# A change to a kernel

A Trainium2 kernel in Tile for eight cores. Each change is traced through the code before it is run; then its result is given, and at the end why.

## The inputs

From the reference program:

~~~python
D_MODEL = 1024
BATCH = 1
SEQ = 256
DEPTH = 1
SSM_GROUP = 16
N_SSM_GROUPS = 32
SSM_WIDTH = SSM_GROUP * N_SSM_GROUPS
SSM_STATE = 64
DT_MIN = 0.001
DT_MAX = 0.1
N_HEADS = 8
HEAD_DIM = 64
ATTN_WIDTH = N_HEADS * HEAD_DIM
MOBA_BLOCK = 256
MOBA_TOPK = 3
Q_CHUNK = 128
ROPE_THETA = 10000.0
D_FF = 2816
RMS_EPS = 1e-6
NEG_INF = -1e30
IN_WIDTH = SSM_WIDTH + 3 * ATTN_WIDTH + 2 * D_MODEL
kernel_name = "hybrid_s5_moba_macaron_block"
_drawn_inputs = setup_float32
def setup_float32(seed: int = 0) -> dict:
    key = jax.random.key(0)
    ks = iter(jax.random.split(key, 40))
    def nrm(shape, scale):
        return jax.random.normal(next(ks), shape, jnp.float32) * scale
    def gain(shape):
        return 1.0 + nrm(shape, 0.01)
    G, P, Hg = N_SSM_GROUPS, SSM_STATE, SSM_GROUP
    a_im_base = jnp.pi * jnp.arange(P, dtype=jnp.float32)
    return {
        "x": nrm((BATCH, SEQ, D_MODEL), 1.0),
        "ffn1_norm": gain((DEPTH, D_MODEL)),
        "ffn1_w_gate": nrm((DEPTH, D_MODEL, D_FF), D_MODEL ** -0.5),
        "ffn1_w_up": nrm((DEPTH, D_MODEL, D_FF), D_MODEL ** -0.5),
        "ffn1_w_down": nrm((DEPTH, D_FF, D_MODEL), D_FF ** -0.5),
        "mix_norm": gain((DEPTH, D_MODEL)),
        "w_in": nrm((DEPTH, D_MODEL, IN_WIDTH), D_MODEL ** -0.5),
        "ssm_a_re": -0.5 + nrm((DEPTH, G, P), 0.01),
        "ssm_a_im": a_im_base + nrm((DEPTH, G, P), 0.01),
        "ssm_b_re": nrm((DEPTH, G, P, Hg), (2.0 * Hg) ** -0.5),
        "ssm_b_im": nrm((DEPTH, G, P, Hg), (2.0 * Hg) ** -0.5),
        "ssm_c_re": nrm((DEPTH, G, Hg, P), (2.0 * P) ** -0.5),
        "ssm_c_im": nrm((DEPTH, G, Hg, P), (2.0 * P) ** -0.5),
        "ssm_d": nrm((DEPTH, SSM_WIDTH), 1.0),
        "ssm_log_dt": jax.random.uniform(next(ks), (DEPTH, G), jnp.float32, math.log(DT_MIN), math.log(DT_MAX)),
        "glu_w": nrm((DEPTH, SSM_WIDTH, SSM_WIDTH), SSM_WIDTH ** -0.5),
        "glu_b": nrm((DEPTH, SSM_WIDTH), 0.01),
        "w_branch_ssm": nrm((DEPTH, SSM_WIDTH, D_MODEL), SSM_WIDTH ** -0.5),
        "w_branch_attn": nrm((DEPTH, ATTN_WIDTH, D_MODEL), ATTN_WIDTH ** -0.5),
        "w_out": nrm((DEPTH, D_MODEL, D_MODEL), D_MODEL ** -0.5),
        "ffn2_norm": gain((DEPTH, D_MODEL)),
        "ffn2_w_gate": nrm((DEPTH, D_MODEL, D_FF), D_MODEL ** -0.5),
        "ffn2_w_up": nrm((DEPTH, D_MODEL, D_FF), D_MODEL ** -0.5),
        "ffn2_w_down": nrm((DEPTH, D_FF, D_MODEL), D_FF ** -0.5),
        "final_norm": gain((D_MODEL,)),
    }
def setup_float32(seed=0):
    import zlib
    import numpy as np
    out = dict(_drawn_inputs(seed))
    spreads = {}
    factors = {'ffn1_norm': 8.0,
     'mix_norm': 8.0,
     'ssm_a_re': 64.0,
     'ssm_a_im': 41.36,
     'ssm_b_re': 60.816,
     'ssm_b_im': 59.384,
     'ssm_c_re': 59.76,
     'ssm_c_im': 59.6,
     'ssm_log_dt': 43.208,
     'glu_b': 200.0,
     'ffn2_norm': 199.436,
     'final_norm': 184.773}
    for name, (base, spread) in spreads.items():
        noise = np.random.default_rng([zlib.crc32(name.encode()), seed]).standard_normal(out[name].shape)
        drawn = base * np.exp(spread * noise) if base else spread * noise
        out[name] = __import__('jax').numpy.asarray(drawn.astype(out[name].dtype))
    for name, factor in factors.items():
        out[name] = (out[name] * factor).astype(out[name].dtype)
    return out
def setup_inputs():
    return {k: jnp.asarray(v).astype(jnp.bfloat16) for k, v in setup_float32(0).items()}
~~~

## The kernel

This version passes the check below.

~~~python
import math
import ml_dtypes
import numpy as np
import concourse.bass as bass
import concourse.tile as tile
from concourse import mybir
from concourse.libnrt import PhysicalAddress, logical_to_physical_core_id
from concourse.replica_groups import get_dma_mask_from_physical
_N_CORES = 8
ALL = ("core_a", "core_b", "hbm")
BF = mybir.dt.bfloat16
F32 = mybir.dt.float32
AF = mybir.ActivationFunctionType
OP = mybir.AluOpType
AX = mybir.AxisListType
D = 1024
T = 256
KT = 8
FF = 352
NJ = 22
TC = 4
NB = T // TC
EPS = 1e-6
NEG = -1e30
MAGIC = 12582912.0
TWO_PI = 6.2831849
def input_shard_spec():
    col = (None, None, ALL)
    return {
        "ffn1_w_gate": col,
        "ffn1_w_up": col,
        "ffn1_w_down": col,
        "ffn2_w_gate": col,
        "ffn2_w_up": col,
        "ffn2_w_down": col,
        "mix_norm": (None, ALL),
        "ffn2_norm": (None, ALL),
        "final_norm": (ALL,),
        "ssm_a_re": (None, ALL, None),
        "ssm_a_im": (None, ALL, None),
        "ssm_b_re": (None, ALL, None, None),
        "ssm_b_im": (None, ALL, None, None),
        "ssm_c_re": (None, ALL, None, None),
        "ssm_c_im": (None, ALL, None, None),
        "ssm_d": (None, ALL),
        "ssm_log_dt": (None, ALL),
        "w_branch_ssm": col,
        "w_branch_attn": col,
        "w_out": col,
    }
def _rope_tables():
    d = np.arange(32, dtype=np.float64)
    inv = (10000.0 ** (-(2.0 * d) / 64.0)).astype(np.float32)
    pos = np.arange(T, dtype=np.float32)
    ang = (inv[:, None] * pos[None, :]).astype(np.float32)
    c = np.cos(ang)
    s = np.sin(ang)
    cos = np.concatenate([c, c, c, c], 0)
    sin = np.concatenate([-s, s, -s, s], 0)
    cos[:64] *= 0.125
    sin[:64] *= 0.125
    return np.ascontiguousarray(np.concatenate([cos, sin], 1).astype(ml_dtypes.bfloat16))
def kernel(tc, ins, outs):
    nc = tc.nc
    out = outs[0]
    V, S, G, PE, SP = nc.vector, nc.scalar, nc.gpsimd, nc.tensor, nc.sync
    groups = [list(range(8))]
    NK = TC + 1
    with (
        tc.sbuf_pool(name="c", bufs=1) as sb,
        tc.psum_pool(name="ps", bufs=1) as pp,
        tc.manual_schedule(),
    ):
        def sbt(shape, dt, name):
            return sb.tile(shape, dt, name=name)
        def bank(shape, dt, name):
            return pp.tile(shape, dt, name=name, tag="bank", bufs=6)
        def accb(shape, dt, name):
            return pp.tile(shape, dt, name=name, tag="acc", bufs=2)
        def tt(o, a, b, op, e=None):
            return (e or V).tensor_tensor(out=o, in0=a, in1=b, op=op)
        def ts(o, a, s1, op0, s2=None, op1=None, e=None):
            if op1 is None:
                return (e or V).tensor_scalar(out=o, in0=a, scalar1=s1, scalar2=None, op0=op0)
            return (e or V).tensor_scalar(out=o, in0=a, scalar1=s1, scalar2=s2, op0=op0, op1=op1)
        def mm(o, l, r, st, sp):
            return PE.matmul(o, lhsT=l, rhs=r, start=st, stop=sp)
        def after(dma, inst):
            tc.add_manual_dep(dma.ins, inst.ins.name, mybir.DependencyInfo(mybir.DependencyClass.Sync, mybir.DependencyReason.DATA), reason="load order")
        ones = sbt([128, 256], BF, "ones")
        identf = sbt([128, 128], F32, "identf")
        onesf = sbt([128, 128], F32, "onesf")
        ident = sbt([128, 128], BF, "ident")
        ident2f = sbt([128, 128], F32, "ident2f")
        ident4f = sbt([128, 128], F32, "ident4f")
        ident2 = sbt([128, 128], BF, "ident2")
        mask = sbt([128, 128], BF, "mask")
        epsc = sbt([128, 1], F32, "epsc")
        onec = sbt([128, 1], F32, "onec")
        scr = sbt([128, 16], F32, "scr")
        a_in = sbt([128, 2, 2], BF, "a_in")
        b_in = sbt([128, 2, 2, 16], BF, "b_in")
        c_in = sbt([64, 2, 2, 64], BF, "c_in")
        ldt = sbt([128, 2], BF, "ldt")
        d_in = sbt([128, 1], BF, "d_in")
        glub = sbt([128, 4], BF, "glub")
        g1 = sbt([128, KT], BF, "g1")
        gains = sbt([128, 2], BF, "gains")
        fgb = sbt([128, 128], BF, "fgb")
        x_sb = sbt([128, 2, D], BF, "x_sb")
        xo_sb = sbt([128, 2, 128], BF, "xo_sb")
        wg = [sbt([128, KT, FF], BF, f"wg{i}") for i in range(2)]
        wu = [sbt([128, KT, FF], BF, f"wu{i}") for i in range(2)]
        wd = [sbt([128, 11, 256], BF, f"wd{i}") for i in range(2)]
        win = sbt([128, KT, 4, 64], BF, "win")
        wga = sbt([128, KT, 2, 128], BF, "wga")
        glw = sbt([128, 4, 512], BF, "glw")
        wbs = sbt([128, 4, 128], BF, "wbs")
        wba = sbt([128, 4, 128], BF, "wba")
        wo = sbt([128, KT, 128], BF, "wo")
        rope = sbt([128, 2, T], BF, "rope")
        rope_d = nc.inline_tensor(_rope_tables(), name="rope_tab")
        Z = sbt([128, 2, TC, 2, 4, 16], BF, "Z")
        Gk = sbt([128, 2, 2, NK, 4, 16], BF, "Gk")
        sc = sbt([128, 2, 2, NB], F32, "sc")
        scz = sbt([128, 2, 2, NB], F32, "scz")
        SS = sbt([128, 2, 2, NB], BF, "SS")
        kk = sbt([128, NB], F32, "kk")
        kki = sbt([128, NB], mybir.dt.int32, "kki")
        hall = [sbt([128, 11, 2, T], BF, f"hall{i}") for i in range(2)]
        xg1 = sbt([128, KT, T], BF, "xg1")
        ssa_ = sbt([128, T], BF, "ssa")
        ssa = ssa_[0:8]
        yall = sbt([128, 4, T], BF, "yall")
        oall = sbt([128, 4, T], BF, "oall")
        mall = sbt([128, KT, T], BF, "mall")
        xg2 = sbt([128, KT, T], BF, "xg2")
        ssb_ = sbt([128, T], BF, "ssb")
        ssb = ssb_[0:8]
        xf = [sbt([128, KT, 128], BF, f"xf{h}") for h in range(2)]
        sf = [sbt([128, KT], F32, f"sf{h}") for h in range(2)]
        shared = [hall[0], hall[1], xg1, ssa_, yall, oall, mall, xg2, ssb_, xf[0], xf[1], sf[0], sf[1]]
        vw = ins["w_in"][0].rearrange("(p j) c -> p j c", j=KT)
        def load_w(i, nm, a, n):
            src = ins[f"ffn{i+1}_w_{nm}"][0].rearrange("(p j) c -> p j c", j=KT)
            return SP.dma_start(out=(wg if nm == "gate" else wu)[i][:, a:a + n], in_=src[:, a:a + n])
        def load_d(i, Rs=range(8), eng=None):
            vd = ins[f"ffn{i+1}_w_down"][0].rearrange("(R j q e) c -> R q j (e c)", R=8, j=11, q=16)
            return [(eng or SP).dma_start(out=wd[i][16 * R:16 * R + 16], in_=vd[R]) for R in Rs]
        def load_win(s):
            return SP.dma_start(out=win[:, :, (0, 2, 3, 1)[s], :], in_=vw[:, :, bass.ds(pid * 64 + 512 * s, 64)])
        def load_wga(s):
            return SP.dma_start(out=wga[:, :, s, :], in_=vw[:, :, bass.ds(pid * 128 + 2048 + 1024 * s, 128)])
        SP.dma_start(out=x_sb[:, 0, :], in_=ins["x"][0, 0:128, :])
        SP.dma_start(out=x_sb[:, 1, :], in_=ins["x"][0, 128:256, :])
        for a, n in ((0, 1), (1, 1), (2, 2), (4, 2), (6, 2)):
            load_w(0, "gate", a, n)
        for a in range(0, KT, 4):
            load_w(0, "up", a, 4)
        pid = SP.partition_id()
        vx = ins["x"][0].rearrange("(h p) d -> p h d", h=2)
        SP.dma_start(out=xo_sb[:], in_=vx[:, :, bass.ds(pid * 128, 128)])
        load_d(0)
        SP.dma_start(out=rope[:], in_=rope_d[:, :].rearrange("p (s t) -> p s t", s=2))
        for ci_, nm in enumerate(("re", "im")):
            SP.dma_start(out=b_in[:, ci_], in_=ins["ssm_b_" + nm][0].rearrange("a b h -> (a b) h").rearrange("(r q) h -> q r h", r=2))
        V.memset(ones[:], 1.0)
        V.memset(epsc[:], EPS)
        V.memset(onec[:], 1.0)
        V.memset(d_in[:], 0.0)
        G.memset(onesf[:], 1.0)
        G.affine_select(out=identf[:], in_=onesf[:], pattern=[[1, 128]], compare_op=OP.is_equal, fill=0.0, base=0, channel_multiplier=-1)
        G.dma_start(out=g1[:], in_=ins["ffn1_norm"][0].rearrange("(p j) -> p j", j=KT))
        vl = ins["ssm_log_dt"][0].rearrange("(r g) -> g r", g=2)
        for g in range(2):
            (G if g == 0 else S).dma_start(out=ldt[g * 64:(g + 1) * 64, :], in_=vl[g:g + 1, :].broadcast_to([64, 2]))
        for ci_, nm in enumerate(("re", "im")):
            (G if ci_ == 0 else S).dma_start(out=a_in[:, ci_, :], in_=ins["ssm_a_" + nm][0].rearrange("a b -> (a b)").rearrange("(r q) -> q r", r=2))
        nscr = [0]
        def warm_act(func, dep):
            i = nscr[0]
            nscr[0] += 1
            n = dep.shape[0]
            S.activation(out=scr[0:n, i:i + 1], in_=dep, func=func, scale=0.0, bias=onec[0:n, 0:1])
        def warm_pe(n, cols=256, dep=None):
            pw = bank([128, 256], F32, f"pw{nscr[0]}")
            nscr[0] += 1
            for i in range(n):
                mm(pw[:, 0:cols], ones[:, 0:128], (dep if dep is not None else ones[:])[:, 0:cols], True, True)
        V.memset(mask[:], 0.0)
        V.memset(scz[:], 1.0)
        V.memset(scz[:, :, :, 0:1], 0.0)
        V.memset(SS[:, :, :, 0:1], 0.0)
        G.iota(kki[:], pattern=[[1, NB]], base=0, channel_multiplier=0)
        G.affine_select(out=mask[:], in_=mask[:], pattern=[[-1, 128]], compare_op=OP.is_ge, fill=NEG, base=0, channel_multiplier=1)
        G.dma_start(out=gains[:, 0:1], in_=ins["mix_norm"][0].rearrange("(p o) -> p o", o=1))
        G.dma_start(out=d_in[0:64], in_=ins["ssm_d"][0].rearrange("(p o) -> p o", o=1))
        V.memset(Z[:], 0.0)
        V.memset(Gk[:], 0.0)
        V.tensor_copy(out=ident[:], in_=identf[:])
        ts(ident2[:], identf[:], 2.0, OP.mult)
        V.tensor_copy(out=kk[:], in_=kki[:])
        V.memset(ssa_[:].bitcast(F32), 0.0)
        V.memset(ssb_[:].bitcast(F32), 0.0)
        v_sb = sbt([128, 2, 128], BF, "v_sb")
        qr = sbt([128, T], BF, "qr")
        kr = sbt([128, T], BF, "kr")
        V.memset(v_sb[:, :, 64:128], 0.0)
        V.memset(qr[64:128].bitcast(F32), 0.0)
        V.memset(kr[64:128].bitcast(F32), 0.0)
        warm_pe(11)
        NS = 30
        with tc.collective(replica_groups=groups, shared_outs=[t[:] for t in shared], sems=NS) as cc:
            sems = list(cc.sems)
            def bcast(dst, src, pattern, **sizes):
                s = sems.pop(0)
                inc = cc.remote_dma_broadcast_einops(dst, src, remote_sem=s, repeat=pattern, sizes=sizes)
                tr = cc.last_trigger
                cc.wait_inc(s, inc, acquire=[dst])
                return tr
            def spread(dst, src, q, j):
                return bcast(dst, src, "R (q j) f -> S (R q) j f", q=q, j=j)
            def rsq(o, i):
                S.activation(out=o, in_=i, func=AF.Abs_reciprocal_sqrt, scale=1.0 / D, bias=epsc[0:o.shape[0], 0:1])
            def t(name, shape, dt=F32):
                return sbt(shape, dt, "s_" + name)
            ar, ai = a_in[:, 0, :], a_in[:, 1, :]
            dt_, ard, th, rr, th4, den, tmp, tmq, nr = [t(n, [128, 2]) for n in "dt ard th rr th4 den tmp tmq nr".split()]
            frr, fi, fa, fb = [t(n, [128, 2]) for n in "frr fi fa fb".split()]
            mk = t("mk", [128, 2, NK])
            ang, ra, ck = t("ang", [128, 2, 2, NK]), t("ra", [128, 2, 2, NK]), t("ck", [128, 2, 2, NK])
            nck = t("nck", [128, 2, NK])
            bang, rb = t("bang", [128, 2, 2, NB]), t("rb", [128, 2, 2, NB])
            EF = t("EF", [128, 2, 2 * NB], BF)
            bb = t("bb", [128, 2, 2, 16])
            t1, t2 = t("t1", [128, 2, 2, 16]), t("t2", [128, 2, 2, 16])
            q1, q2 = t("q1", [128, 2, 2, TC, 16]), t("q2", [128, 2, 2, TC, 16])
            r1, r2 = t("r1", [128, 2, 2, NK, 16]), t("r2", [128, 2, 2, NK, 16])
            cT, cs = t("cT", [128, 2, 64]), t("cs", [128, 2, 2, 16])
            Kt = t("Kt", [64, TC + 1, 64], BF)
            V.memset(Kt[:, 0], 0.0)
            ZT = t("ZT", [64, 2, TC, 2, 128], BF)
            wsw = sbt([128, KT, 2, 2, 32], BF, "wsw")
            def kb(n):
                return kk[:, 0:n].unsqueeze(1).broadcast_to([128, 2, n])
            def b2(ap, n):
                return ap.unsqueeze(2).broadcast_to([128, 2, n])
            def setup_a():
                tt(th[:], ai, dt_[:], OP.mult, e=G)
                tt(den[:], ar, ar, OP.mult, e=G)
                ts(th[:], th[:], 1.0 / (2.0 * math.pi), OP.mult, e=G)
                tt(tmp[:], ai, ai, OP.mult, e=G)
                ts(rr[:], th[:], MAGIC, OP.add, MAGIC, OP.subtract, e=G)
                tt(den[:], den[:], tmp[:], OP.add, e=G)
                tt(th[:], th[:], rr[:], OP.subtract, e=G)
                pass
            def setup_b():
                tt(ang[:, 1], kb(NK), b2(th[:], NK), OP.mult, e=G)
                ts(th4[:], th[:], float(TC), OP.mult, e=G)
                ts(ang[:, 0], ang[:, 1], 0.25, OP.add, e=G)
                ts(rr[:], th4[:], MAGIC, OP.add, MAGIC, OP.subtract, e=G)
                ts(ra[:], ang[:], MAGIC, OP.add, MAGIC, OP.subtract, e=G)
                tt(th4[:], th4[:], rr[:], OP.subtract, e=G)
                tt(ang[:], ang[:], ra[:], OP.subtract, e=G)
            def setup_b2():
                tt(bang[:, 1], kb(NB), b2(th4[:], NB), OP.mult, e=G)
                ts(bang[:, 0], bang[:, 1], 0.25, OP.add, e=G)
            def setup_cb0():
                for c in range(2):
                    tt(ck[:, c], ck[:, c], mk[:], OP.mult)
                ts(nck[:], ck[:, 1], -1.0, OP.mult)
            def setup_cb():
                ni = ck[:, 1, :, 1]
                ts(gm[:, 0:1], gains[:, 0:1], 0.5, OP.mult)
                ts(nr[:], ck[:, 0, :, 1], 1.0, OP.subtract)
                tt(tmq[:], ni, ai, OP.mult)
                tt(fb[:], ni, ar, OP.mult)
                tt(fa[:], nr[:], ar, OP.mult)
                tt(tmp[:], nr[:], ai, OP.mult)
                tt(fa[:], fa[:], tmq[:], OP.add)
                tt(fb[:], fb[:], tmp[:], OP.subtract)
                tt(frr[:], fa[:], den[:], OP.mult)
                tt(fi[:], fb[:], den[:], OP.mult)
            def b3(ap2):
                return ap2.unsqueeze(2).broadcast_to([128, 2, 16])
            def bk(ap, n):
                return ap.unsqueeze(2).broadcast_to([128, 2, n, 16])
            def kc(ap, n):
                return ap.unsqueeze(3).broadcast_to([128, 2, n, 16])
            PL = [(0, 1, OP.subtract), (1, 0, OP.add)]
            def setup_d():
                for c, (p, q, op) in enumerate(PL):
                    tt(t1[:, c], b3(frr[:]), b_in[:, p], OP.mult)
                    tt(t2[:, c], b3(fi[:]), b_in[:, q], OP.mult)
                for c, (p, q, op) in enumerate(PL):
                    tt(bb[:, c], t1[:, c], t2[:, c], op)
                for c, (p, q, op) in enumerate(PL):
                    tt(q1[:, c], bk(bb[:, p], TC), kc(ck[:, 0, :, 0:TC], TC), OP.mult)
                    tt(q2[:, c], bk(bb[:, q], TC), kc(ck[:, 1, :, 0:TC], TC), OP.mult)
                setup_d2(0)
            def setup_d2(pr, cs_=(0, 1)):
                for c in cs_:
                    p, q, op = PL[c]
                    for hf in range(2):
                        sl = slice(hf * 64, hf * 64 + 64)
                        tt(Z[sl, pr, :, c, 2 * pr + hf, :], q1[sl, c, pr], q2[sl, c, pr], op)
            def setup_c1():
                pc = bank([128, 2, 64], BF, "pc")
                for c in range(2):
                    PE.transpose(pc[:, c, :], c_in[:, c].rearrange("p a b -> p (a b)"), ident[0:64, 0:64])
                for hf in range(2):
                    sl = slice(hf * 64, hf * 64 + 64)
                    pv_ = pc[:].rearrange("p c (r g h) -> p c r g h", r=2, g=2)
                    S.activation(out=cs[sl], in_=pv_[sl, :, :, hf, :], func=AF.Copy)
            def setup_e():
                g0 = None
                for c in range(2):
                    i = tt(r1[:, c], bk(cs[:, 0], NK), kc(ck[:, 0] if c == 0 else nck[:], NK), OP.mult, e=G)
                    g0 = g0 or i
                    tt(r2[:, c], bk(cs[:, 1], NK), kc(ck[:, 1 - c], NK), OP.mult, e=G)
                return g0
            def setup_f(c, e, hfs=range(2)):
                for hf in hfs:
                    sl = slice(hf * 64, hf * 64 + 64)
                    for pr in range(2):
                        tt(Gk[sl, pr, c, :, 2 * pr + hf, :], r1[sl, c, pr], r2[sl, c, pr], OP.subtract, e=e)
            def setup_z(pr):
                pz = bank([128, TC, 128], BF, f"pz{pr}")
                for k in range(TC):
                    PE.transpose(pz[:, k, :], Z[:, pr, k].rearrange("p c a b -> p (c a b)"), ident[:])
                for c in range(2):
                    V.tensor_copy(out=ZT[:, pr, :, c], in_=pz[64 * c:64 * c + 64])
            def setup_k():
                pk = bank([128, TC, 64], F32, "pk")
                for c in range(2):
                    for pr in range(2):
                        zf = Z[:, pr].rearrange("p k c a b -> p (k c a b)")[:, 64 * c:64 * c + 128]
                        mm(pk[:], zf, Gk[:, pr, c, 0:TC].rearrange("p k a b -> p k (a b)"), c + pr == 0, c + pr == 2)
                    if c == 0:
                        mm(pk[:, 0], dI[:], ident[:, 0:64], False, False)
                return pk
            xT = sbt([128, KT, T], BF, "xT")
            ss0 = sbt([128, 2], F32, "ss0")
            junk = sbt([128, D], BF, "junk")
            junk2 = sbt([128, D], BF, "junk2")
            g1f = sbt([128, KT], F32, "g1f")
            gm = sbt([128, 2], F32, "gm")
            V.tensor_copy(out=g1f[:], in_=g1[:])
            dg = sbt([128, 2, 128], F32, "dg")
            perm = sbt([128, 128], BF, "perm")
            inv0 = sbt([128, T], F32, "inv0")
            xoT = sbt([128, T], BF, "xoT")
            S.activation(out=junk[:], in_=x_sb[:, 0, :], func=AF.Square, accum_out=ss0[:, 0:1])
            S.activation(out=dt_[:], in_=ldt[:], func=AF.Exp)
            S.activation(out=junk[:], in_=x_sb[:, 1, :], func=AF.Square, accum_out=ss0[:, 1:2])
            pts = []
            for h in range(2):
                pt = bank([128, KT, 128], BF, f"pt{h}")
                pts.append(pt)
                xv = x_sb[:, h, :].rearrange("p (c j) -> p j c", j=KT)
                for j in range(KT):
                    PE.transpose(pt[:, j, :], xv[:, j, :], ident[:])
            def evac(h, a, n):
                hs = slice(h * 128, (h + 1) * 128)
                tt(xT[:, a:a + n, hs], pts[h][:, a:a + n, :], g1f[:, a:a + n].unsqueeze(2).broadcast_to([128, n, 128]), OP.mult)
            evac(0, 0, 2)
            tt(ard[:], ar, dt_[:], OP.mult)
            tt(mk[:], kb(NK), b2(ard[:], NK), OP.mult)
            S.activation(out=mk[:], in_=mk[:], func=AF.Exp)
            setup_a()
            setup_b()
            setup_b2()
            for b_ in range(4):
                G.tensor_copy(out=perm[:, 32 * b_:32 * b_ + 32], in_=ident[:, 32 * (b_ ^ 1):32 * (b_ ^ 1) + 32])
            for ci_, nm in enumerate(("re", "im")):
                vc = ins["ssm_c_" + nm][0].rearrange("g h p -> (g h) p")
                G.dma_start(out=c_in[:, ci_], in_=vc.unsqueeze(1).broadcast_to([64, 2, 64]))
            for h in range(2):
                G.memset(xf[h][:], 1.0)
                G.memset(sf[h][:], 1.0)
            evac(1, 0, 2)
            evac(0, 2, 3)
            evac(1, 2, 3)
            evac(0, 5, 3)
            rsq(ss0[:], ss0[:])
            for j in range(5, 8):
                S.activation(out=xT[:, j, 128:256], in_=pts[1][:, j, :], func=AF.Copy, scale=g1f[:, j:j + 1])
            warm_act(AF.Silu, ss0[:, 0:1])
            for h in range(2):
                ts(dg[:, h], identf[:], ss0[:, h:h + 1], OP.mult)
            pinv = accb([128, T], F32, "pinv")
            def inv0_step():
                for h in range(2):
                    mm(pinv[:, h * 128:(h + 1) * 128], onesf[:], dg[:, h], True, True)
                V.tensor_copy(out=inv0[:], in_=pinv[:])
            M = [128, 128, 96]
            hl = [None]
            def ffn(i, xin, inv, gorder, hooks):
                if i == 0:
                    pg = [bank([128, T], F32, f"pg{i}{q}") for q in range(3)]
                    pu_ = [bank([128, T], F32, f"pu{i}{q}") for q in range(3)]
                else:
                    pgu = [bank([128, T], F32, f"p{'gu'[w]}{i}{q}") for q in range(3) for w in range(2)]
                    pg, pu_ = pgu[0::2], pgu[1::2]
                HV = ((0, 128), (128, 128))
                gs, us = [[sbt([128, T], BF if i == 1 else F32, f"{n}{i}{q}") for q in range(3)] for n in ("gs", "us")]
                gf = [sbt([128, T], F32, f"gf{i}{q}") for q in range(3)]
                hh = [sbt([128, T], BF, f"hh{i}{q}") for q in range(3)]
                def part(W, P_, q, k0, k1, a=0, n=T):
                    m = M[q]
                    for k in range(k0, k1):
                        mm(P_[q][0:m, a:a + n], W[:, k, 128 * q:128 * q + m], xin[:, k, a:a + n], k == 0, k == KT - 1)
                def f_g(q):
                    m = M[q]
                    tt(gf[q][0:m], pg[q][0:m], inv[0:m], OP.mult)
                    S.activation(out=gs[q][0:m], in_=gf[q][0:m], func=AF.Silu)
                def f_u(q):
                    m = M[q]
                    tt(us[q][0:m], gs[q][0:m], (invb if i == 1 else inv)[0:m], OP.mult)
                def send_h(q, a, n):
                    jj = M[q] // 32
                    tot = 0
                    s_h = None
                    for e in range(2):
                        if e == 0 or q > 0:
                            s_h = sems.pop(0)
                            tot = 0
                        tot += cc.remote_dma_broadcast_einops(hall[i][:, 4 * q:4 * q + jj, e, a:a + n], hh[q][e:M[q]:2, a:a + n], remote_sem=s_h,
                                                              repeat="R (j q) f -> S (R q) j f", sizes=dict(q=16, j=jj))
                        if q > 0:
                            cc.wait_inc(s_h, tot, acquire=[hall[i][:, 4 * q:4 * q + jj, e, a:a + n]])
                    if q == 0:
                        cc.wait_inc(s_h, tot, acquire=[hall[i][:, 4 * q:4 * q + jj, :, a:a + n]])
                def f_h(q, halves=((0, T),)):
                    m = M[q]
                    for a, n in halves:
                        hl[0] = tt(hh[q][0:m, a:a + n], us[q][0:m, a:a + n], pu_[q][0:m, a:a + n], OP.mult)
                        send_h(q, a, n)
                if gorder is None:
                    part(wg[i], pg, 0, 0, 8, 0, 128)
                    part(wu[i], pu_, 0, 0, 8, 0, 128)
                    hooks[0]()
                    part(wg[i], pg, 0, 0, 8, 128, 128)
                    part(wu[i], pu_, 0, 0, 8, 128, 128)
                    f_g(0)
                    tt(us[0][:], pu_[0][:], inv[:], OP.mult)
                    V.tensor_copy(out=invb[:], in_=inv[:])
                    tt(hh[0][:], gs[0][:], us[0][:], OP.mult)
                    send_h(0, 0, T)
                    part(wg[i], pg, 1, 0, 8)
                    f_g(1)
                    part(wu[i], pu_, 1, 0, 8)
                    tt(us[1][:], pu_[1][:], inv[:], OP.mult)
                    tt(hh[1][:], gs[1][:], us[1][:], OP.mult)
                    send_h(1, 0, T)
                    part(wg[i], pg, 2, 0, 8)
                    for h in range(2):
                        tt(gf[2][0:96, HS[h]], pg[2][0:96, HS[h]], inv[0:96, HS[h]], OP.mult)
                        S.activation(out=gs[2][0:96, HS[h]], in_=gf[2][0:96, HS[h]], func=AF.Silu)
                    part(wu[i], pu_, 2, 0, 8)
                    for h in range(2):
                        tt(us[2][0:96, HS[h]], gs[2][0:96, HS[h]], invb[0:96, HS[h]], OP.mult)
                    for h in range(2):
                        tt(hh[2][0:96, HS[h]], us[2][0:96, HS[h]], pu_[2][0:96, HS[h]], OP.mult)
                    send_h(2, 0, T)
                else:
                    for n, (w, q, k0, k1) in enumerate(gorder):
                        part((wg, wu)[w][i], (pg, pu_)[w], q, k0, k1)
                        if n in hooks:
                            hooks[n]()
                    f_g(0)
                    S.activation(out=ck[:], in_=ang[:], func=AF.Sin, scale=TWO_PI)
                    f_g(1)
                    V.reciprocal(den[:], den[:])
                    f_u(0)
                    f_h(0)
                    f_g(2)
                    setup_cb0()
                    f_u(1)
                    ts(rb[:], bang[:], MAGIC, OP.add, MAGIC, OP.subtract)
                    f_h(1)
                    tt(bang[:], bang[:], rb[:], OP.subtract, e=G)
                    f_u(2)
                    setup_cb()
                    f_h(2)
                return hl[0]
            HS = (slice(0, 128), slice(128, 256))
            def emit_x(pd, scale, gcol, dst, ssdst, name, mid=None, warm=0, hook=None, xs_in=None):
                pay = sbt([128, T], BF, name + "pay")
                sq = sbt([128, T], BF, name + "sq")
                xs = xs_in if xs_in is not None else sbt([128, T], F32, name + "xs")
                sqis = []
                def pay_sq(h):
                    ts(pay[:, HS[h]], pd[h][:], gm[:, gcol:gcol + 1], OP.mult)
                    sqis.append(S.activation(out=sq[:, HS[h]], in_=pd[h][:], func=AF.Square, scale=scale))
                    spread(dst[:, :, HS[h]], pay[:, HS[h]], 16, 8)
                ssr = sbt([1, T], BF, name + "ssr")
                ssi = []
                def ss_part(sl):
                    pss = bank([128, sl.stop - sl.start], F32, f"{name}pss{sl.start}")
                    mm(pss[:], ones[:, 0:128], sq[:, sl], True, True)
                    if mid:
                        ssi.append(sqis[1])
                        S.activation(out=ssr[:, sl], in_=pss[0:1], func=AF.Copy)
                    else:
                        ssi.append(V.tensor_copy(out=ssr[:, sl], in_=pss[0:1]))
                def ss_send(sl):
                    bcast(ssdst[:, sl], ssr[:, sl], "R o f -> S (R o) f")
                def xs_copy(h):
                    S.activation(out=xs[:, HS[h]], in_=pd[h][:], func=AF.Copy, scale=scale)
                if mid:
                    pre, post = mid
                    pay_sq(0)
                    pay_sq(1)
                    pre()
                    ss_part(slice(0, T))
                    ss_send(slice(0, T))
                    xs_copy(0)
                    xs_copy(1)
                    post()
                else:
                    pay_sq(0)
                    xs_copy(0)
                    pay_sq(1)
                    xs_copy(1)
                    warm_pe(warm, 128, pay[:])
                    ss_part(HS[0])
                    hook(0)
                    ss_send(HS[0])
                    ss_part(HS[1])
                    ss_send(HS[1])
                return xs, ssi[-1]
            gord = [(0, q, k0, k1) for k0, k1 in ((0, 1), (1, 2), (2, 4), (4, 5)) for q in range(3)]
            gord += [(0, 0, 5, 8), (0, 1, 5, 8), (1, 0, 0, 4), (0, 2, 5, 7), (1, 0, 4, 8), (0, 2, 7, 8), (1, 1, 0, 8), (1, 2, 0, 8)]
            hlast = ffn(0, xT, inv0, gord, {11: inv0_step})
            setup_c1()
            po = bank([128, T], BF, "po")
            for h in range(2):
                PE.transpose(po[:, h * 128:(h + 1) * 128], xo_sb[:, h, :], ident[:])
            S.activation(out=xoT[:], in_=po[:], func=AF.Copy)
            S.activation(out=EF[:], in_=bang[:].rearrange("p a b c -> p a (b c)"), func=AF.Sin, scale=TWO_PI)
            setup_e()
            L = load_win(0)
            after(L, hlast)
            load_win(3)
            setup_d()
            setup_d2(1, (0,))
            setup_f(0, G)
            df = sbt([128, 1], F32, "df")
            S.activation(out=df[:], in_=d_in[:], func=AF.Copy)
            dI = sbt([128, 128], BF, "dI")
            S.activation(out=dI[:], in_=identf[:], func=AF.Copy, scale=df[:, 0:1])
            warm_act(AF.Abs_reciprocal_sqrt, df[:, 0:1])
            pd1 = [accb([128, 128], F32, f"pd1{h}") for h in range(2)]
            def down1(h, cs_):
                for c in cs_:
                    mm(pd1[h][:], wd[0][:, c // 2, (c % 2) * 128:(c % 2) * 128 + 128], hall[0][:, c // 2, c % 2, HS[h]], c == 0, c == NJ - 1)
            warm_pe(2)
            down1(0, range(8))
            down1(1, range(8))
            for h in range(2):
                mm(pd1[h][:], ident2[:], xoT[:, HS[h]], False, False)
            for cs_ in (range(8, 16, 2), range(9, 16, 2), (16, 18, 20), (17, 19, 21)):
                for h in range(2):
                    down1(h, cs_)
            pks = []
            def x1_pre():
                setup_d2(1, (1,))
                setup_f(1, V, (0,))
                setup_f(1, G, (1,))
                setup_z(0)
            def x1_post():
                setup_z(1)
                pks.append(setup_k())
                tt(sc[:], scz[:], mk[:, :, TC:TC + 1].unsqueeze(1).broadcast_to([128, 2, 2, NB]), OP.mult, e=G)
                ts(ident4f[:], identf[:], 4.0, OP.mult, e=G)
            x1s, tr1 = emit_x(pd1, 0.5, 0, xg1, ssa, "x1", (x1_pre, x1_post))
            L = load_win(1)
            after(L, tr1)
            load_win(2)
            load_wga(0)
            SP.dma_start(out=glub[:], in_=ins["glu_b"][0].rearrange("(p j) -> p j", j=4))
            SP.dma_start(out=glw[:], in_=ins["glu_w"][0].rearrange("(p j) c -> p j c", j=4))
            load_wga(1)
            SP.dma_start(out=gains[:, 1:2], in_=ins["ffn2_norm"][0].rearrange("(p o) -> p o", o=1))
            SP.dma_start(out=wbs[:], in_=ins["w_branch_ssm"][0].rearrange("(p j) c -> p j c", j=4))
            SP.dma_start(out=wba[:], in_=ins["w_branch_attn"][0].rearrange("(p j) c -> p j c", j=4))
            pgt = [accb([128, T], F32, f"pgt{w}") for w in range(2)]
            gt = sbt([128, 2, T], F32, "gt")
            sg = sbt([128, 2, T], BF, "sg")
            def gates(w, k0=0, k1=KT):
                for k in range(k0, k1):
                    mm(pgt[w][:], wga[:, k, w, :], xg1[:, k, :], k == 0, k == KT - 1)
            pu = bank([128, T], F32, "pu")
            pinv1 = bank([128, T], F32, "inv1p")
            inv1 = sbt([128, T], F32, "inv1")
            uv_sb = sbt([128, NB, TC], BF, "uv_sb")
            uv2 = uv_sb[:].rearrange("p a b -> p (a b)")
            u_sb = uv_sb[0:64]
            def pu_mm(h, k0, k1):
                for k in range(k0, k1):
                    mm(pu[:, HS[h]], win[:, k, 0:2, :], xg1[:, k, HS[h]], k == 0, k == KT - 1)
            pu_mm(0, 0, 8)
            warm_pe(1)
            mm(pinv1[:], ones[:, 0:128], ssa_[:], True, True)
            rsq(inv1[:], pinv1[:])
            pu_mm(1, 0, 8)
            tt(uv2, pu[:], inv1[:], OP.mult)
            S.activation(out=Kt[:, 1:TC + 1], in_=pks[0][0:64], func=AF.Copy)
            warm_act(AF.Gelu_apprx_tanh, inv1[:, 0:1])
            pV = bank([128, 2, 2, NB], F32, "pV")
            for pr in range(2):
                for c in range(2):
                    for s_ in range(TC):
                        mm(pV[:, c, pr, :], ZT[:, pr, TC - 1 - s_, c, :], u_sb[:, :, s_], s_ == 0, s_ == TC - 1)
            py = bank([128, TC, NB], F32, "py")
            for tI in range(TC):
                for s_ in range(tI + 1):
                    mm(py[:, tI, :], Kt[:, tI - s_:tI - s_ + 2, :].rearrange("p k a -> p (k a)"), u_sb[:, :, s_], tI == 0 and s_ == 0, False)
            pv = bank([128, 2, 64], BF, "pv")
            for h in range(2):
                PE.transpose(pv[:, h, :], uv_sb[64:128].rearrange("p a b -> p (a b)")[:, HS[h]], ident[64:128, 64:128])
            q_sb = sbt([128, T], BF, "q_sb")
            pqk = bank([128, T], F32, "pqk")
            for k in range(KT):
                mm(pqk[:], win[:, k, 2:4, :], xg1[:, k, :], k == 0, k == KT - 1)
            S.activation(out=q_sb[:], in_=pqk[:], func=AF.Copy)
            pqs = bank([128, T], F32, "pqs")
            gates(0, 0, 4)
            mm(pqs[:], perm[:], q_sb[:], True, True)
            gates(0, 4)
            VE = sbt([128, 2, 2 * NB], BF, "VE")
            VF = sbt([128, 2, 2 * NB], BF, "VF")
            pVv = pV[:].rearrange("p c r j -> p c (r j)")
            def bc2(ap):
                return ap.unsqueeze(1).broadcast_to([128, 2, 2 * NB])
            tt(VE[:], pVv, bc2(EF[:, 0]), OP.mult)
            tt(VF[:], pVv, bc2(EF[:, 1]), OP.mult)
            W_ = sbt([128, 2, 2 * NB], BF, "W_")
            tt(W_[:, 0], VE[:, 0], VF[:, 1], OP.add)
            tt(W_[:, 1], VE[:, 1], VF[:, 0], OP.subtract)
            z_ = sbt([128, 2, 2 * NB], BF, "z_")
            V.tensor_tensor_scan(out=z_[:].rearrange("p a b -> p (a b)"), data0=sc[:].rearrange("p a b c -> p (a b c)"),
                                 data1=W_[:].rearrange("p a b -> p (a b)"), initial=0.0, op0=OP.mult, op1=OP.add)
            qa = sbt([128, T], BF, "qa")
            qb = sbt([128, T], BF, "qb")
            rn = sbt([128, 2, T], BF, "rn")
            for s_ in range(2):
                tt(rn[:, s_], rope[:, s_], inv1[:], OP.mult, e=G)
            tt(qa[:], q_sb[:], rn[:, 0], OP.mult, e=G)
            ts(ident2f[:], identf[:], 2.0, OP.mult, e=G)
            ZE = sbt([128, 2, 2 * NB], BF, "ZE")
            ZF = sbt([128, 2, 2 * NB], BF, "ZF")
            tt(ZE[:], z_[:], bc2(EF[:, 0]), OP.mult)
            tt(ZF[:], z_[:], bc2(EF[:, 1]), OP.mult)
            zr = lambda Z_, c: Z_[:, c].rearrange("p (r j) -> p r j", r=2)[:, :, 0:NB - 1]
            tt(SS[:, 0, :, 1:NB], zr(ZE, 0), zr(ZF, 1), OP.subtract)
            tt(SS[:, 1, :, 1:NB], zr(ZF, 0), zr(ZE, 1), OP.add)
            tt(qb[:], pqs[:], rn[:, 1], OP.mult)
            tt(kr[0:64], qa[64:128], qb[64:128], OP.add)
            tt(qr[0:64], qa[0:64], qb[0:64], OP.add)
            V.tensor_copy(out=v_sb[:, :, 0:64], in_=pv[:])
            glubh = sbt([128, 4], F32, "glubh")
            ts(glubh[:], glub[:], 0.5, OP.mult)
            for tI in range(TC):
                for pr in range(2):
                    for c in range(2):
                        mm(py[:, tI, :], Gk[:, pr, c, tI:tI + 2].rearrange("p k a b -> p (k a b)"), SS[:, c, pr, :], False, tI == TC - 1 and pr == 1 and c == 1)
            y_sb = sbt([64, NB, TC], BF, "y_sb")
            gy = S.activation(out=y_sb[:], in_=py[64:128].rearrange("p a b -> p b a"), func=AF.Gelu_apprx_tanh)
            try_ = spread(yall[:], y_sb[:].rearrange("p a b -> p (a b)"), 16, 4)
            L = SP.dma_start(out=wo[:], in_=ins["w_out"][0].rearrange("(p j) c -> p j c", j=KT))
            after(L, gy)
            load_w(1, "gate", 0, 4)
            load_w(1, "gate", 4, 2)
            load_w(1, "gate", 6, 2)
            gates(1, 0, 3)
            P = sbt([128, 2, T], BF, "P")
            nmx = sbt([128, 2], F32, "nmx")
            sm = sbt([128, 2], F32, "sm")
            pSs = [bank([128, T], F32, f"pS{h}") for h in range(2)]
            mm(pSs[0][:, 0:128], qr[:, 0:128], kr[:, 0:128], True, False)
            mm(pSs[0][:, 0:128], ident[:], mask[:], False, True)
            mm(pSs[1][:, 0:128], qr[:, 128:256], kr[:, 0:128], True, True)
            mm(pSs[1][:, 128:256], qr[:, 128:256], kr[:, 128:256], True, False)
            mm(pSs[1][:, 128:256], ident[:], mask[:], False, True)
            gates(1, 3)
            for h in range(2):
                nk = 128 * (h + 1)
                V.tensor_reduce(out=nmx[:, h:h + 1], in_=pSs[h][:, 0:nk], axis=AX.X, op=OP.max, negate=True)
                S.activation(out=P[:, h, 0:nk], in_=pSs[h][:, 0:nk], func=AF.Exp, bias=nmx[:, h:h + 1], accum_out=sm[:, h:h + 1])
            yg = sbt([128, 4, T], BF, "yg")
            tz = sbt([128, 4, T], BF, "tz")
            pzs = []
            def glu_mm(j2, j0=0, j1=4):
                if j0 == 0:
                    pzs.append(bank([128, T], F32, f"pzz{j2}"))
                for j in range(j0, j1):
                    mm(pzs[j2][:], glw[:, j, :].rearrange("p (q c) -> p c q", c=4)[:, j2, :], yall[:, j, :], j == 0, j == 3)
            def tz_(j2):
                S.activation(out=tz[:, j2], in_=pzs[j2][:], func=AF.Tanh, bias=glubh[:, j2:j2 + 1], scale=0.5)
            def yg_(j2):
                return V.scalar_tensor_tensor(out=yg[:, j2], in0=tz[:, j2], scalar=1.0, in1=yall[:, j2], op0=OP.add, op1=OP.mult)
            pT = bank([128, 2, T], BF, "pT")
            PT = sbt([128, 2, T], BF, "PT")
            def nrm(h):
                nk = 128 * (h + 1)
                V.reciprocal(sm[:, h:h + 1], sm[:, h:h + 1])
                ts(P[:, h, 0:nk], P[:, h, 0:nk], sm[:, h:h + 1], OP.mult)
            def trp(h):
                for kt in range(h + 1):
                    PE.transpose(pT[:, kt, HS[h]], P[:, h, kt * 128:(kt + 1) * 128], ident[:])
            po_ = [bank([128, 128], F32, f"po_{h}") for h in range(2)]
            o_sb = sbt([64, T], BF, "o_sb")
            for w in range(2):
                tt(gt[:, w], pgt[w][:], inv1[:], OP.mult)
            nrm(0)
            nrm(1)
            glu_mm(0)
            tz_(0)
            S.activation(out=sg[:, 0], in_=gt[:, 0], func=AF.Tanh, scale=0.5)
            trp(0)
            glu_mm(1)
            tz_(1)
            S.activation(out=sg[:, 1], in_=gt[:, 1], func=AF.Tanh, scale=0.5)
            V.tensor_copy(out=PT[:, 0, HS[0]], in_=pT[:, 0, HS[0]])
            trp(1)
            mm(po_[0][:], v_sb[:, 0], PT[:, 0, HS[0]], True, True)
            gpt = V.tensor_copy(out=PT[:, :, HS[1]], in_=pT[:, :, HS[1]])
            go = ts(o_sb[:, HS[0]], po_[0][0:64], 2.0, OP.mult)
            spread(oall[:, :, HS[0]], o_sb[:, HS[0]], 16, 4)
            glu_mm(2)
            mm(po_[1][:], v_sb[:, 0], PT[:, 0, HS[1]], True, False)
            mm(po_[1][:], v_sb[:, 1], PT[:, 1, HS[1]], False, True)
            go = yg_(0)
            ts(o_sb[:, HS[1]], po_[1][0:64], 2.0, OP.mult)
            spread(oall[:, :, HS[1]], o_sb[:, HS[1]], 16, 4)
            after(load_w(1, "up", 0, 4), go)
            tz_(2)
            yg_(1)
            glu_mm(3)
            for h in range(2):
                S.activation(out=tz[:, 3, HS[h]], in_=pzs[3][:, HS[h]], func=AF.Tanh, bias=glubh[:, 3:4], scale=0.5)
            yg_(2)
            px2 = [accb([128, 128], F32, f"px2{h}") for h in range(2)]
            pa = [bank([128, 128], F32, f"pa{h}") for h in range(2)]
            pb = [bank([128, 128], F32, f"pb{h}") for h in range(2)]
            m1 = sbt([128, T], BF, "m1")
            m2 = sbt([128, T], BF, "m2")
            mg = sbt([128, T], BF, "mg")
            def yg3(h):
                V.scalar_tensor_tensor(out=yg[:, 3, HS[h]], in0=tz[:, 3, HS[h]], scalar=1.0, in1=yall[:, 3, HS[h]], op0=OP.add, op1=OP.mult)
            def pb_mm(h):
                for j in range(4):
                    mm(pb[h][:], wba[:, j, :], oall[:, j, HS[h]], j == 0, j == 3)
            def merge(h):
                V.scalar_tensor_tensor(out=m1[:, HS[h]], in0=sg[:, 0, HS[h]], scalar=1.0, in1=pa[h][:], op0=OP.add, op1=OP.mult)
                V.scalar_tensor_tensor(out=m2[:, HS[h]], in0=sg[:, 1, HS[h]], scalar=1.0, in1=pb[h][:], op0=OP.add, op1=OP.mult)
                r_ = tt(mg[:, HS[h]], m1[:, HS[h]], m2[:, HS[h]], OP.add)
                spread(mall[:, :, HS[h]], mg[:, HS[h]], 16, 8)
                return r_
            yg3(0)
            yg3(1)
            for j in range(3):
                for h in range(2):
                    mm(pa[h][:], wbs[:, j, :], yg[:, j, HS[h]], j == 0, False)
            mm(pa[0][:], wbs[:, 3, :], yg[:, 3, HS[0]], False, True)
            pb_mm(0)
            merge(0)
            warm_act(AF.Abs_reciprocal_sqrt, sg[:, 1, 0:1])
            mm(pa[1][:], wbs[:, 3, :], yg[:, 3, HS[1]], False, True)
            pb_mm(1)
            for h in range(2):
                mm(px2[h][:], ident4f[:], x1s[:, HS[h]], True, False)
            tmg = merge(1)
            after(load_w(1, "up", 4, 2), tmg)
            load_w(1, "up", 6, 2)
            warm_pe(9, 128, dep=mg[:, HS[0]])
            for h in range(2):
                for k in range(KT):
                    mm(px2[h][:], wo[:, k, :], mall[:, k, HS[h]], False, k == KT - 1)
            ts(gm[:, 1:2], gains[:, 1:2], 0.25, OP.mult)
            x2s = sbt([128, T], F32, "x2xs")
            pd2 = [accb([128, 128], F32, f"pd2{h}") for h in range(2)]
            x2hi = sbt([128, 128], BF, "x2hi")
            x2lo = sbt([128, 128], BF, "x2lo")
            def pd2_split():
                V.tensor_copy(out=x2hi[:], in_=x2s[:, HS[1]])
                tt(x2lo[:], x2s[:, HS[1]], x2hi[:], OP.subtract)
            def pd2_res(h):
                if h == 1:
                    mm(pd2[1][:], x2hi[:], ident2[:], False, False)
                    mm(pd2[1][:], x2lo[:], ident2[:], False, False)
                    return
                mm(pd2[h][:], x2s[:, HS[h]], ident2f[:], h == 0, False)
            _, tr2 = emit_x(px2, 0.25, 1, xg2, ssb, "x2", None, 2, pd2_res, x2s)
            pd2_split()
            L = load_d(1)[0]
            after(L, tr2)
            SP.dma_start(out=fgb[:], in_=ins["final_norm"].rearrange("(o p) -> o p", o=1).broadcast_to([128, 128]))
            def inv2_step():
                for h in range(2):
                    mm(p2[h][:], ones[:, 0:128], ssb_[:, HS[h]], True, True)
                    rsq(inv2t[:, HS[h]], p2[h][:])
            p2 = [bank([128, 128], F32, f"inv2p{h}") for h in range(2)]
            inv2t = sbt([128, T], F32, "inv2")
            invb = sbt([128, T], BF, "inv2b")
            ffn(1, xg2, inv2t, None, {0: inv2_step})
            def down2(h, cs_):
                for c in cs_:
                    mm(pd2[h][:], hall[1][:, c // 2, c % 2, HS[h]], wd[1][:, c // 2, (c % 2) * 128:(c % 2) * 128 + 128], h == 1 and c == 0, c == NJ - 1)
            warm_act(AF.Abs_reciprocal_sqrt, inv2t[:, 0:1])
            for cs_ in (range(8), range(8, 16, 2), range(9, 16, 2), (16, 18, 20), (17, 19, 21)):
                for h in range(2):
                    down2(h, cs_)
                if cs_[0] == 8:
                    pd2_res(1)
            pay = sbt([128, T], BF, "x3pay")
            ssl = sbt([128, 2], F32, "ssl")
            sq3 = sbt([128, 128], F32, "x3sq")
            for h in range(2):
                S.activation(out=sq3[:], in_=pd2[h][:], func=AF.Square, scale=0.5, accum_out=ssl[:, h:h + 1])
                V.scalar_tensor_tensor(out=pay[:, HS[h]], in0=pd2[h][:], scalar=0.5, in1=fgb[:], op0=OP.mult, op1=OP.mult)
            fsem = [sems.pop(0) for _ in range(4)]
            for arm in tc.SwitchCoreId([mybir.EngineType.Pool], n=512):
                r = arm.logical % _N_CORES
                first = arm.logical - r
                node = arm.node_id_4
                phys = [logical_to_physical_core_id(first + k, node) for k in range(_N_CORES)]
                dst = PhysicalAddress.from_phys(phys[0], node_id=node)
                masks = [get_dma_mask_from_physical(p_, dst.phys) for p_ in phys]
                total = sum(m.bit_count() for m in masks)
                parts = [(a_, b_) for h in range(2) for a_, b_ in ((sf[h][:, r:r + 1], ssl[:, h:h + 1]), (xf[h][:, r], pay[:, HS[h]]))]
                for k, (a_, b_) in enumerate(parts):
                    cc.remote_dma(a_, b_, remote_sem=fsem[k], pid=dst.pnc, routing_id=dst.rid, dma_engine_mask=masks[r])
                if r == 0:
                    for k in range(4):
                        cc.wait_inc(fsem[k], total, acquire=[(sf, xf)[k % 2][k // 2][:]])
            ss3 = sbt([128, 2], F32, "ss3")
            inv3 = sbt([128, 2], F32, "inv3")
            of = sbt([128, 2, KT, 128], BF, "of")
            for h in range(2):
                S.activation(out=sq3[:, 0:KT], in_=sf[h][:], func=AF.Copy, accum_out=ss3[:, h:h + 1])
                rsq(inv3[:, h:h + 1], ss3[:, h:h + 1])
            for h, cuts in ((0, (0, 4, 8)), (1, (0, 4, 8))):
                for a, b, eng in zip(cuts, cuts[1:], (SP, SP)):
                    ts(of[:, h, a:b], xf[h][:, a:b], inv3[:, h:h + 1], OP.mult)
                    eng.dma_start(out=out[0, HS[h], a * 128:b * 128], in_=of[:, h, a:b].rearrange("p a b -> p (a b)"))
            SP.clobber_nop([SP.lower_ap(t[:]) for t in (ssl, pay)])
            SP.keepalive_nop([SP.lower_ap(t[:]) for t in (hall[0], hall[1], xg1, ssa_, yall, oall, mall, xg2, ssb_, wd[1], wu[1], wg[1], sf[0], sf[1], xf[0], xf[1])])
~~~

## The check

Each version is built for the chip and then run in the instruction-level simulator with its race detector on. The run must end, and the outputs must be finite and agree with the reference within bounds. A version can fail by a data race, a semaphore race, a deadlock, NaN or inf, wrong values, a read of memory that it has not written, or a refusal by the build. The simulator fills memory that was never written with NaN and refuses most reads of bytes that still belong to an earlier tile. Tile gives a tile its slot at its first write; tiles of one tag take their slots in the order in which the code first writes them, while other ready work may be reordered; a deadlock over slots is found when the kernel is built. The race detector takes semaphore waits and drains, with what follows from them, as order. Queue order serves between TensorE's matmuls and transposes, except in the row-tile case below; on another engine it does not order a compute instruction's write after an earlier compute instruction's read, whatever the distance. It also counts as data races, when nothing orders them, two engines on one PSUM bank and 32-partition quadrant, reads included; two matmuls from different row tiles of one tiling mode into one bank and quadrant; and two Pool instructions in which different Q7 cores both read or both write the same 16 partitions, the cores being counted from each operand's start partition. A wait on an engine's compute instruction covers its earlier compute instructions. Most reads of SBUF or PSUM bytes last written under another tensor's name are refused, padding included.

## Change 1, to the kernel above

~~~diff
--- before.py
+++ after.py
@@ -674,7 +674,6 @@
             load_w(1, "gate", 0, 4)
             load_w(1, "gate", 4, 2)
             load_w(1, "gate", 6, 2)
-            gates(1, 0, 3)
             P = sbt([128, 2, T], BF, "P")
             nmx = sbt([128, 2], F32, "nmx")
             sm = sbt([128, 2], F32, "sm")
@@ -684,7 +683,7 @@
             mm(pSs[1][:, 0:128], qr[:, 128:256], kr[:, 0:128], True, True)
             mm(pSs[1][:, 128:256], qr[:, 128:256], kr[:, 128:256], True, False)
             mm(pSs[1][:, 128:256], ident[:], mask[:], False, True)
-            gates(1, 3)
+            gates(1)
             for h in range(2):
                 nk = 128 * (h + 1)
                 V.tensor_reduce(out=nmx[:, h:h + 1], in_=pSs[h][:, 0:nk], axis=AX.X, op=OP.max, negate=True)
@@ -712,8 +711,7 @@
                     PE.transpose(pT[:, kt, HS[h]], P[:, h, kt * 128:(kt + 1) * 128], ident[:])
             po_ = [bank([128, 128], F32, f"po_{h}") for h in range(2)]
             o_sb = sbt([64, T], BF, "o_sb")
-            for w in range(2):
-                tt(gt[:, w], pgt[w][:], inv1[:], OP.mult)
+            tt(gt[:, 0], pgt[0][:], inv1[:], OP.mult)
             nrm(0)
             nrm(1)
             glu_mm(0)
@@ -726,6 +724,7 @@
             V.tensor_copy(out=PT[:, 0, HS[0]], in_=pT[:, 0, HS[0]])
             trp(1)
             mm(po_[0][:], v_sb[:, 0], PT[:, 0, HS[0]], True, True)
+            tt(gt[:, 1], pgt[1][:], inv1[:], OP.mult)
             gpt = V.tensor_copy(out=PT[:, :, HS[1]], in_=pT[:, :, HS[1]])
             go = ts(o_sb[:, HS[0]], po_[0][0:64], 2.0, OP.mult)
             spread(oall[:, :, HS[0]], o_sb[:, HS[0]], 16, 4)
~~~

### Trace

1. Hunks in order.
 - Hunk 1 drops `gates(1, 0, 3)`, three matmuls into `pgt[1]` (tag "acc", bufs=2).
 - Hunk 2 turns `gates(1, 3)` into `gates(1)`: k runs 0..7 into the same [128, 256] fp32 bank, reading `wga[:, k, 1, :]` and `xg1[:, k, :]`.
 - Hunk 3 replaces the loop `for w in range(2): tt(gt[:, w], pgt[w][:], inv1[:], OP.mult)` by its w=0 trip.
 - Hunk 4 puts the w=1 trip after `mm(po_[0][:], ...)`, before `gpt = V.tensor_copy(out=PT[:, :, HS[1]], ...)`. It touches `gt[:, 1]`, `pgt[1]` and `inv1`. No semaphore, tag or shape changes.

2. Hunks 1 and 2: is the accumulation group still whole? `mm(pgt[w][:], wga[:, k, w, :], xg1[:, k, :], k == 0, k == KT - 1)` with k0=0, k1=8 gives start at k=0, middle trips such as k=3 with neither flag, and stop at k=7. Formerly 0..2 and 3..7 made the same eight. The start clears bits over a whole bank and its quadrants, as the Trainium skill's PSUM page says, but `pgt[1]` has its own bank: 256 fp32 use 1 KiB of it, and `pSs` lies under tag "bank". The sum keeps its value.

3. Does the later first write of `pgt[1]` disturb the "acc" slots? The tag's sequence is pinv, pd1 x2, pgt0, pgt1, px2 x2, pd2 x2. `gates(0, 0, 4)` still writes `pgt[0]` first and `gates(1)` writes `pgt[1]` second. `px2[0]` is first written by `mm(px2[h][:], ident4f[:], x1s[:, HS[h]], True, False)`, long after. Its slot waits for the `gt[:, 0]` read and `px2[1]`'s for the moved `gt[:, 1]` read. Both reads stand earlier in the code and need nothing from `px2`, so no slot cycle appears.

4. Hunk 3: who uses `gt[:, 0]`? `S.activation(out=sg[:, 0], in_=gt[:, 0], func=AF.Tanh, scale=0.5)` follows `tz_(0)`, after the retained tt. Write, then read: Tile makes the cross-engine wait. This half is sound.

5. Hunk 4: who uses `gt[:, 1]`, and where? The new text runs:
 - `tt(gt[:, 0], ...)`, `nrm(0)`, `nrm(1)`, `glu_mm(0)`, `tz_(0)`, the `sg[:, 0]` activation, `trp(0)`;
 - `glu_mm(1)`, `tz_(1)`, then `S.activation(out=sg[:, 1], in_=gt[:, 1], func=AF.Tanh, scale=0.5)`;
 - the copy into `PT[:, 0, HS[0]]`, `trp(1)`, `mm(po_[0][:], ...)`;
 - only now `tt(gt[:, 1], pgt[1][:], inv1[:], OP.mult)`.
 The reader comes three statements before the writer.

6. Might another write fill `gt[:, 1]` earlier? `gt = sbt([128, 2, T], F32, "gt")` is only an allocation. The names touching it are the two tt calls and the two Tanh activations; no memset covers it. Each partition row is 2 x 256 x 4 = 2048 bytes: bytes 0..1023 hold w=0 and are written, while bytes 1024..2047 have no writer before the Tanh.

7. Could Tile draw the edge the other way, so that ScalarE waits for the moved multiply? Dependencies come from the access history as instructions are traced. At the activation the history holds no write of the w=1 half, so no RAW wait is made. When the tt is traced it finds an earlier reader and receives a WAR wait on ScalarE. That wait fixes the bad order: every schedule runs the Tanh before the write. Hence there is no race on these bytes, only a read of unwritten ones.

8. What do the bytes hold? The SBUF pool has bufs=1 and `gt` has its own name, so no second tile of its tag precedes it. The simulator puts NaN in never-written memory, and most reads of bytes of an earlier tile are refused. The first bad event is therefore the read itself. If it were let through, `sg[:, 1]` would be NaN, then `m2` by `V.scalar_tensor_tensor(out=m2[:, HS[h]], in0=sg[:, 1, HS[h]], ...)`, `mg`, and by broadcast `mall` on every core.

9. Remaining place: the moved multiply's own operands. One PSUM input (`pgt[1]`) and one SBUF input (`inv1`) are legal on VectorE, both starting at partition 0. Its neighbours, the `PT` copies, touch other tiles. `pgt[1]` is complete by then through the RAW wait on the k=7 matmul. Nothing fails here.

10. Weighing: the regrouped matmuls, the slots and the moved operands hold. The Tanh of `gt[:, 1]` ahead of its only writer is certain on every schedule and is met before any output. The forecast is a read of never-written SBUF; NaN spreading from that same read is the nearest alternative label.

Verdict before the run: it reads memory that it has not written, or goes out of bounds (chance of passing: 2 in 100).

### Result

The version read memory that it had not written, or went out of bounds.

~~~text
concourse.bass_interp.WorkerFailure: Worker process crashed during simulation: 1 (exit code 1), 2 (exit code 1), 3 (exit code 1), 4 (exit code 1), 5 (exit code 1), 6 (exit code 1), 7 (exit code 1), 8 (exit code 1)
Worker 1 raised RuntimeError: Attempt to read data for sbuf tensor gt_596 (id: 122) accessed memory that's uninitialized
(The other workers' errors are in this exception's `raised`, and on stderr.)
~~~

## Trying a fix

Step 5 already found this fault, and steps 6 to 8 predicted its form: the message's tensor `gt_596` is `gt`, whose w=1 half the `sg[:, 1]` Tanh reads three statements ahead of its only writer, the moved `tt(gt[:, 1], ...)`. The write has to come first.

~~~diff
--- before.py
+++ after.py
@@ -721,9 +721,9 @@
             glu_mm(1)
             tz_(1)
-            S.activation(out=sg[:, 1], in_=gt[:, 1], func=AF.Tanh, scale=0.5)
             V.tensor_copy(out=PT[:, 0, HS[0]], in_=pT[:, 0, HS[0]])
             trp(1)
             mm(po_[0][:], v_sb[:, 0], PT[:, 0, HS[0]], True, True)
             tt(gt[:, 1], pgt[1][:], inv1[:], OP.mult)
+            S.activation(out=sg[:, 1], in_=gt[:, 1], func=AF.Tanh, scale=0.5)
             gpt = V.tensor_copy(out=PT[:, :, HS[1]], in_=pT[:, :, HS[1]])
             go = ts(o_sb[:, HS[0]], po_[0][0:64], 2.0, OP.mult)
~~~

The Tanh now follows the moved multiply, so the trace records a write of `gt[:, 1]` before its read and Tile makes the wait. `sg[:, 1]` is first used in `merge(0)` and the `warm_act` after it, both far below. `tz_(2)` comes later on ScalarE and needs nothing from the multiply. `px2[1]` still waits only for a read written earlier. No semaphore, tag or size changes, so only an unseen second fault remains as risk. Chance of passing: 94 in 100.

The patched version passed the check.

The run confirms that the fault is gone and that no second one lay behind it, in the simulator; the patched version was not run on a chip. It is a cure: the read now follows its write, with no order added beyond that dependency. The regrouped matmuls and the late multiply stay. What is given up is the Tanh's earlier place in the code, ahead of `trp(1)` and `mm(po_[0][:], ...)`. Its place among ScalarE's own instructions, between `tz_(1)` and `tz_(2)`, is unchanged, but it now waits for a multiply that stands behind the copy into `PT[:, 0, HS[0]]` on VectorE.

## Why change 1 failed

Two things decide the case: in the code `sbt` only allocates, and Tile orders a read after a write only when the write is traced first. A later write can only be held behind the read. Before the change the loop over w filled both halves of `gt` ahead of either Tanh.

A chip would be harmed too (not run): the Tanh would take leftover SBUF bytes into `sg[:, 1]`, then `m2`, `mg` and `mall`.

The trace in hindsight. The forecast was right. Steps 5 to 7 decided it: the order of reader and writer, the absence of another writer, and the dependency drawn from the reader to the later write. Recounted: 2 x 256 x 4 = 2048 bytes a row with the halves split at 1024; eight matmuls for k 0 to 7; nine "acc" tiles in the order given; three statements between the Tanh and the multiply. The patched version keeps the regrouped matmuls and the late multiply, so its run bears out steps 2, 3 and 9 in the simulator. That NaN would reach `mall` was not run, since the read was refused first.

To carry over. When a change splits a loop of writes and moves one trip later, find the first reader of that slice and check that the moved write still precedes it in code order.
